# A change to a kernel

A Trainium2 kernel in Tile. Each change is traced through the code before it is run; then its result is given, and at the end why.

## The inputs

From the reference program:

~~~python
D_MODEL = 1024
BATCH = 1
SEQ = 512
DEPTH = 1
N_META = 16
D_FF = 2816
D_CONV = 512
CONV_WIDTH = 31
D_SSM = 512
SSM_GROUP = 16
N_SSM_GROUPS = D_SSM // SSM_GROUP
SSM_STATE = 64
N_BRANCHES = 2
D_IN = 2 * D_CONV + D_SSM + N_BRANCHES * D_MODEL
DT_MIN = 1e-3
DT_MAX = 1e-1
EPS = 1e-6
kernel_name = "hybrid_meta_conformer_conv_s5_gated_macaron"
~~~

The reference program's inputs, by name, type and shape:

~~~text
x: float32 [1, 512, 1024]
meta_tokens: float32 [16, 1024]
ffn1_norm: float32 [1, 1024]
ffn1_w1: float32 [1, 1024, 2816]
ffn1_w3: float32 [1, 1024, 2816]
ffn1_w2: float32 [1, 2816, 1024]
mix_norm: float32 [1, 1024]
w_in: float32 [1, 1024, 3584]
b_gate: float32 [1, 2048]
conv_dw: float32 [1, 31, 512]
conv_dw_b: float32 [1, 512]
conv_ln_g: float32 [1, 512]
conv_ln_b: float32 [1, 512]
conv_proj: float32 [1, 512, 1024]
ssm_lam_re: float32 [1, 32, 64]
ssm_lam_im: float32 [1, 32, 64]
ssm_log_dt: float32 [1, 32]
ssm_b_re: float32 [1, 32, 64, 16]
ssm_b_im: float32 [1, 32, 64, 16]
ssm_c_re: float32 [1, 32, 16, 64]
ssm_c_im: float32 [1, 32, 16, 64]
ssm_d: float32 [1, 512]
ssm_w_v: float32 [1, 512, 1024]
ssm_w_g: float32 [1, 512, 1024]
w_out: float32 [1, 1024, 1024]
ffn2_norm: float32 [1, 1024]
ffn2_w1: float32 [1, 1024, 2816]
ffn2_w3: float32 [1, 1024, 2816]
ffn2_w2: float32 [1, 2816, 1024]
final_norm: float32 [1024]
~~~

## The kernel

This version passes the check below.

~~~python
import math
from contextlib import ExitStack
import concourse.bass as bass
import concourse.tile as tile
from concourse import mybir
from concourse.masks import make_identity
from concourse._compat import with_exitstack
F32 = mybir.dt.float32
F32R = mybir.dt.float32r
I32 = mybir.dt.int32
AF = mybir.ActivationFunctionType
ALU = mybir.AluOpType
P = 128
NMETA = 16
S = 512
L = S + NMETA
D = 1024
KD = D // P
FF = 2816
CHUNKS = (8, 8, 6)
DC = 512
KC = DC // P
CW = 31
G = 32
H = 16
T = 8
C = L // T
CM = NMETA // T
CX = C - CM
HALF = L // 2
EPS = 1e-6
MAGIC = float(1.5 * 2 ** 23)
@with_exitstack
def tile_hybrid_block(
    ctx: ExitStack, tc: tile.TileContext,
    x, meta_tokens, ffn1_norm, ffn1_w1, ffn1_w3, ffn1_w2, mix_norm, w_in, b_gate,
    conv_dw, conv_dw_b, conv_ln_g, conv_ln_b, conv_proj,
    lam_re, lam_im, log_dt, b_re, b_im, c_re, c_im, d_skip, w_v, w_g, w_out,
    ffn2_norm, ffn2_w1, ffn2_w3, ffn2_w2, final_norm, out,
):
    nc = tc.nc
    x, out = x[0], out[0]
    (ffn1_norm, ffn1_w1, ffn1_w3, ffn1_w2, mix_norm, w_in, b_gate, conv_dw, conv_dw_b,
     conv_ln_g, conv_ln_b, conv_proj, lam_re, lam_im, log_dt, b_re, b_im, c_re, c_im, d_skip,
     w_v, w_g, w_out, ffn2_norm, ffn2_w1, ffn2_w3, ffn2_w2) = (
        a[0] for a in (ffn1_norm, ffn1_w1, ffn1_w3, ffn1_w2, mix_norm, w_in, b_gate, conv_dw,
                       conv_dw_b, conv_ln_g, conv_ln_b, conv_proj, lam_re, lam_im, log_dt,
                       b_re, b_im, c_re, c_im, d_skip, w_v, w_g, w_out, ffn2_norm, ffn2_w1,
                       ffn2_w3, ffn2_w2))
    V, A, PL = nc.vector, nc.scalar, nc.gpsimd
    cst = ctx.enter_context(tc.tile_pool(name="cst", bufs=1))
    hp = ctx.enter_context(tc.tile_pool(name="hp", bufs=1))
    op = ctx.enter_context(tc.tile_pool(name="op", bufs=1))
    rawp = ctx.enter_context(tc.tile_pool(name="rawp", bufs=4))
    wsp = ctx.enter_context(tc.tile_pool(name="wsp", bufs=3))
    tp = ctx.enter_context(tc.tile_pool(name="tp", bufs=2))
    rp = ctx.enter_context(tc.tile_pool(name="rp", bufs=2))
    psp = ctx.enter_context(tc.tile_pool(name="psp", bufs=3, space=bass.MemoryType.PSUM))
    psm = ctx.enter_context(tc.tile_pool(name="psm", bufs=2, space=bass.MemoryType.PSUM))
    seq = [0]
    def nm(s):
        seq[0] += 1
        return f"{s}_{seq[0]}"
    def pair():
        return psp.tile([P, 2, 512], F32, tag="pp", name=nm("pp"))
    def bank():
        return psm.tile([P, 512], F32, tag="pm", name=nm("pm"))
    def tmp():
        return tp.tile([P, L], F32, tag="t", name=nm("t"), bufs=4)
    def tmp2(tag="m", bufs=2):
        return tp.tile([P, L], F32, tag=tag, name=nm(tag), bufs=bufs)
    ident = cst.tile([P, P], F32, name="ident")
    make_identity(nc, ident)
    ones = cst.tile([P, P], F32, name="ones")
    V.memset(ones, 1.0)
    mhalf = cst.tile([P, 1], F32, name="mhalf")
    V.memset(mhalf, -0.5)
    def cols(ap, n, name):
        t = cst.tile([P, n], F32, name=name)
        A.dma_start(t, ap.rearrange("(k p) -> p k", p=P))
        return t
    h = [hp.tile([P, T, C], F32, name=f"h{k}") for k in range(KD)]
    hv = [t.rearrange("p t c -> p (t c)") for t in h]
    xh = [op.tile([P, L], F32R, tag=f"xh{k}", name=f"xh{k}") for k in range(KD)]
    xl = [op.tile([P, L], F32R, tag=f"xl{k}", name=f"xl{k}") for k in range(KD)]
    def half2(ap):
        return ap.rearrange("p (n c) -> p n c", n=2)
    def split(hi, lo, src):
        A.copy(hi, src)
        V.tensor_tensor(lo, src, hi.bitcast(F32), op=ALU.subtract)
    def load_w(ap, nk, ncol=P):
        raw = rawp.tile([P, 8 * P], F32, tag="raw", name=nm("raw"))
        n = nk * ncol
        nc.sync.dma_start(raw[:, :n].rearrange("p (k c) -> p k c", k=nk),
                          ap.rearrange("(k p) c -> p k c", p=P))
        hi = wsp.tile([P, 8 * P], F32R, tag="whi", name=nm("whi"))
        lo = wsp.tile([P, 8 * P], F32R, tag="wlo", name=nm("wlo"))
        split(hi[:, :n], lo[:, :n], raw[:, :n])
        return (hi[:, :n].rearrange("p (k c) -> p k c", k=nk),
                lo[:, :n].rearrange("p (k c) -> p k c", k=nk))
    def mm3(outs, w, mov, nk, off=0):
        wh, wl = w
        for k in range(nk):
            for j, (a, lo) in enumerate(((wh, 0), (wl, 0), (wh, 1))):
                for n, o in enumerate(outs):
                    nc.tensor.matmul(o, a[:, k, off:off + P], mov(k, n, lo),
                                     start=(k == 0 and j == 0), stop=(k == nk - 1 and j == 2))
    def operand(k, src, gcol, n):
        dh, dl = xh[k][:, :n], xl[k][:, :n]
        if len(src.shape) == 3:
            dh = dh.rearrange("p (t c) -> p t c", t=T)
            dl = dl.rearrange("p (t c) -> p t c", t=T)
        A.activation(dh, src, AF.Copy, scale=gcol)
        V.scalar_tensor_tensor(dl, src, gcol, dh.bitcast(F32), op0=ALU.mult, op1=ALU.subtract)
    class SumSq:
        def __init__(self, n):
            self.n, self.acc = n, None
        def add(self, src):
            n = self.n
            sq = tmp2("sqa", 1) if self.acc is None else tmp2("sq")
            o = sq[:, :n]
            if len(src.shape) == 3:
                o = o.rearrange("p (t c) -> p t c", t=T)
            A.activation(o, src, AF.Square)
            if self.acc is None:
                self.acc = sq
            else:
                PL.tensor_tensor(self.acc[:, :n], self.acc[:, :n], sq[:, :n], op=ALU.add)
        def rstd(self, n_mean):
            n = self.n
            nb = -(-n // P)
            ps = bank()
            rc = cst.tile([P, 2, 8], F32, tag="rc", name=nm("rc"), bufs=2)
            if n % P:
                V.memset(rc[:, 0, nb - 1:nb], 1.0)
            for b in range(nb):
                w = min(P, n - b * P)
                nc.tensor.matmul(ps[:w, b:b + 1], self.acc[:, b * P:b * P + w], ones[:, 0:1],
                                 start=True, stop=True)
                if b == n // P - 1:
                    V.tensor_scalar(rc[:, 0, :b + 1], ps[:, :b + 1], 1.0 / n_mean, EPS,
                                    op0=ALU.mult, op1=ALU.add)
                elif w < P:
                    V.tensor_scalar(rc[:w, 0, b:b + 1], ps[:w, b:b + 1], 1.0 / n_mean, EPS,
                                    op0=ALU.mult, op1=ALU.add)
            PL.tensor_tensor(rc[:, 1, :nb], rc[:, 0, :nb], mhalf.to_broadcast([P, nb]), op=ALU.pow)
            r = rp.tile([P, L], F32, tag="r", name=nm("r"))
            for b in range(nb):
                w = min(P, n - b * P)
                if b % 4 == 0:
                    ps = bank()
                nc.tensor.matmul(ps[:, (b % 4) * P:(b % 4) * P + w],
                                 rc[:w, 1, b:b + 1].to_broadcast([w, P]), ident[:w, :w],
                                 start=True, stop=True)
                if b % 4 == 3 or b == nb - 1:
                    lo = b // 4 * 512
                    m = b * P + w - lo
                    V.tensor_copy(r[:, lo:lo + m], ps[:, :m])
            return r
    def mov528(k, n, lo):
        return (xl if lo else xh)[k][:, n * HALF:(n + 1) * HALF]
    def mov512(k, n, lo):
        return (xl if lo else xh)[k][:, :S]
    def movx(k, n, lo):
        return (xl if lo else xh)[k].rearrange("p (t c) -> p t c", t=T)[:, :, CM:]
    def ffn_up(hid, w1, w3, f, r, full, hh, hl):
        cs = slice(f * P, (f + 1) * P)
        wa = load_w(w1[:, cs], KD)
        if full:
            pa = pair()
            oa = pa[:, :, :HALF]
            mm3([pa[:, 0, :HALF], pa[:, 1, :HALF]], wa, mov528, KD)
        else:
            pa = pair()
            oa = pa[:, 0, :]
            mm3([oa], wa, mov512, KD)
        wb = load_w(w3[:, cs], KD)
        if full:
            pb = pair()
            ob = pb[:, :, :HALF]
            mm3([pb[:, 0, :HALF], pb[:, 1, :HALF]], wb, mov528, KD)
        else:
            ob = pa[:, 1, :]
            mm3([ob], wb, mov512, KD)
        n = L if full else S
        vw = half2 if full else (lambda a: a)
        t1, t2 = tmp()[:, :n], tmp()[:, :n]
        rr = vw(r[:, :n])
        V.tensor_tensor(vw(t1), oa, rr, op=ALU.mult)
        A.activation(t1, t1, AF.Silu)
        V.tensor_tensor(vw(t2), ob, rr, op=ALU.mult)
        V.tensor_tensor(t2, t2, t1, op=ALU.mult)
        a = hid.tile([P, L], F32R, tag="hh", name=nm("hh"))
        b = hid.tile([P, L], F32R, tag="hl", name=nm("hl"))
        split(a[:, :n], b[:, :n], t2)
        hh.append(a)
        hl.append(b)
    GH = G * H
    kd = tc.dram_tile([H, G * (2 * T - 1) * H], F32, name="kd")
    kdv = kd.rearrange("h (g l k) -> h g l k", g=G, l=2 * T - 1)
    bd = tc.dram_tile([P, G * P], F32, name="bd")
    cd = tc.dram_tile([P, T * GH], F32, name="cd")
    ud = tc.dram_tile([DC, L], F32, name="ud")
    yd = tc.dram_tile([DC, S], F32, name="yd")
    ucol = cst.tile([P, 2, G], F32, name="ucol")
    r8 = cst.tile([P, G], F32, name="r8")
    def prepare_ssm(prep):
        sm = {}
        def small(name):
            if name not in sm:
                sm[name] = prep.tile([P, G], F32, tag="s_" + name, name="s_" + name)
            return sm[name]
        def big(tag, name):
            return prep.tile([P, GH], F32, tag=tag, name=name)
        def g3d(t):
            return t.rearrange("p (g h) -> p g h", g=G)
        sgn = small("sgn")
        V.memset(sgn[:64, 0:1], 1.0)
        V.memset(sgn[64:, 0:1], -1.0)
        sg = sgn[:, 0:1]
        nat = prep.tile([G, 3, P], F32, name="nat")
        for j in range(2):
            cs = slice(j * 64, (j + 1) * 64)
            A.dma_start(nat[:, 0, cs], lam_re)
            A.dma_start(nat[:, 1, cs], lam_im)
        ldt = prep.tile([G, 1], F32, name="ldt")
        A.dma_start(ldt, log_dt.rearrange("(g o) -> g o", o=1))
        V.memset(nat[:, 2, :], 0.0)
        V.tensor_scalar(nat[:, 2, :], nat[:, 2, :], ldt, None, op0=ALU.add)
        ps = bank()
        for j in range(3):
            nc.tensor.transpose(ps[:, j * G:(j + 1) * G], nat[:, j, :], ident[:G, :G])
        lr, li, ld = small("lr"), small("li"), small("ld")
        for j, t in enumerate((lr, li, ld)):
            V.tensor_copy(t, ps[:, j * G:(j + 1) * G])
        def ts(o, i, a, op0, b=None, op1=None):
            if op1 is None:
                V.tensor_scalar(o, i, a, None, op0=op0)
            else:
                V.tensor_scalar(o, i, a, b, op0=op0, op1=op1)
        def tt(o, a, b, op):
            V.tensor_tensor(o, a, b, op=op)
        def stt(o, a, s, b, op0, op1):
            V.scalar_tensor_tensor(o, a, s, b, op0=op0, op1=op1)
        mul, add, sub = ALU.mult, ALU.add, ALU.subtract
        nn, rr, pw = small("nn"), small("rr"), small("pw")
        ii = prep.tile([P, G], I32, name="ii")
        def exp_parts(y, em):
            ts(y, y, -87.0, ALU.max, 88.0, ALU.min)
            ts(nn, y, 1.4426950408889634, mul, MAGIC, add)
            ts(nn, nn, MAGIC, sub)
            stt(rr, nn, -0.693359375, y, mul, add)
            stt(rr, nn, 2.12194440e-4, rr, mul, add)
            cf = [1.0 / math.factorial(k) for k in range(8, 0, -1)]
            ts(em, rr, cf[0], mul)
            for c in cf[1:]:
                stt(em, em, c, rr, add, mul)
            ts(ii, nn, 127.0, add, float(2 ** 23), mul)
            V.tensor_copy(pw, ii.bitcast(F32))
        dt, ex, em, th = small("dt"), small("ex"), small("em"), small("th")
        e1 = small("e1")
        exp_parts(ld, e1)
        stt(dt, e1, 1.0, pw, add, mul)
        xx = small("xx")
        tt(xx, lr, dt, mul)
        tt(th, li, dt, mul)
        exp_parts(xx, e1)
        stt(ex, e1, 1.0, pw, add, mul)
        tt(em, e1, pw, mul)
        stt(em, pw, -1.0, em, add, add)
        ts(nn, th, 1.0 / (2 * math.pi), mul, MAGIC, add)
        ts(nn, nn, MAGIC, sub)
        stt(th, nn, -6.28125, th, mul, add)
        stt(th, nn, -1.9350051879882812e-3, th, mul, add)
        stt(th, nn, -3.0199159819567e-7, th, mul, add)
        ts(th, th, 0.5, mul)
        ts(th, th, -1.6, ALU.max, 1.6, ALU.min)
        v2, sn, cn = small("v2"), small("sn"), small("cn")
        tt(v2, th, th, mul)
        sf = [(-1) ** k / math.factorial(2 * k + 1) for k in range(7, 0, -1)]
        ts(sn, v2, sf[0], mul)
        for c in sf[1:]:
            stt(sn, sn, c, v2, add, mul)
        stt(sn, sn, 1.0, th, add, mul)
        cf = [(-1) ** k / math.factorial(2 * k) for k in range(8, 0, -1)]
        ts(cn, v2, cf[0], mul)
        for c in cf[1:]:
            stt(cn, cn, c, v2, add, mul)
        ts(cn, cn, 1.0, add)
        cm, sy, cy = small("cm"), small("sy"), small("cy")
        tt(cm, sn, sn, mul)
        ts(cm, cm, -2.0, mul)
        stt(sy, sn, 2.0, cn, mul, mul)
        ts(cy, cm, 1.0, add)
        pr = [None] + [small(f"ar{l}") for l in range(1, T + 1)]
        pi = [None] + [small(f"ai{l}") for l in range(1, T + 1)]
        tt(pr[1], ex, cy, mul)
        tt(pi[1], ex, sy, mul)
        nr, den, fr, fi, q = small("nr"), small("den"), small("fr"), small("fi"), small("q")
        tt(nr, em, cy, mul)
        tt(nr, nr, cm, add)
        tt(den, lr, lr, mul)
        tt(q, li, li, mul)
        tt(den, den, q, add)
        V.reciprocal(den, den)
        tt(fr, nr, lr, mul)
        tt(q, pi[1], li, mul)
        tt(fr, fr, q, add)
        tt(fr, fr, den, mul)
        tt(fi, pi[1], lr, mul)
        tt(q, nr, li, mul)
        tt(fi, fi, q, sub)
        tt(fi, fi, den, mul)
        def cmul(o_r, o_i, a_r, a_i, b_r, b_i):
            tt(o_r, a_r, b_r, mul)
            tt(q, a_i, b_i, mul)
            tt(o_i, a_r, b_i, mul)
            tt(den, a_i, b_r, mul)
            tt(o_r, o_r, q, sub)
            tt(o_i, o_i, den, add)
        for l in range(2, T + 1):
            cmul(pr[l], pi[l], pr[l // 2], pi[l // 2], pr[l - l // 2], pi[l - l // 2])
        tt(r8, ex, ex, mul)
        tt(r8, r8, r8, mul)
        tt(r8, r8, r8, mul)
        ts(sy, sy, sg, mul)
        tr, ti = small("nr"), small("fr2")
        cmul(tr, ti, cy, sy, cy, sy)
        cmul(cy, sy, tr, ti, tr, ti)
        cmul(ucol[:, 0, :], ucol[:, 1, :], cy, sy, cy, sy)
        def bc(t):
            return t.unsqueeze(2).to_broadcast([P, G, H])
        pb1, pb2 = big("b1", "pb1"), big("b2", "pb2")
        bre, bim = b_re.rearrange("g p h -> p g h"), b_im.rearrange("g p h -> p g h")
        A.dma_start(g3d(pb1)[:64], bre)
        A.dma_start(g3d(pb1)[64:], bim)
        A.dma_start(g3d(pb2)[:64], bim)
        A.dma_start(g3d(pb2)[64:], bre)
        ts(pb2[:64], pb2[:64], -1.0, mul)
        t1, t2 = big("b3", "bt1"), big("b4", "bt2")
        p1, p2 = big("b5", "p1"), big("b6", "p2")
        def lin(o, s1, m1, s2, m2, op, t):
            o = o if len(o.shape) == 3 else g3d(o)
            PL.tensor_tensor(g3d(t), bc(s2), g3d(m2), op=mul)
            PL.tensor_tensor(o, bc(s1), g3d(m1), op=mul)
            PL.tensor_tensor(o, o, g3d(t), op=op)
        lin(p1, fr, pb1, fi, pb2, add, t1)
        lin(p2, fr, pb2, fi, pb1, sub, t2)
        xm = prep.tile([P, G, T, H], F32, tag="q16", name="xm")
        xg = xm.rearrange("p g l h -> p g (l h)")
        V.tensor_copy(xm[:, :, 0, :], g3d(p1))
        for l in range(1, T):
            lin(xm[:, :, l, :], pr[l], p1, pi[l], p2, add, (t1, t2)[l % 2])
        cn1, cn2 = big("b1", "cn1"), big("b2", "cn2")
        n1, n2 = (t.rearrange("p (j q) -> p j q", j=4) for t in (cn1, cn2))
        cre, cim = (a.rearrange("(j g) h p -> (g h) j p", j=4) for a in (c_re, c_im))
        A.dma_start(n1[:, :, :64], cre)
        A.dma_start(n1[:, :, 64:], cim)
        A.dma_start(n2[:, :, :64], cim)
        A.dma_start(n2[:, :, 64:], cre)
        pc1, pc2 = bank(), bank()
        for j in range(4):
            nc.tensor.transpose(pc1[:, j * P:(j + 1) * P], n1[:, j, :], ident)
            nc.tensor.transpose(pc2[:, j * P:(j + 1) * P], n2[:, j, :], ident)
        q1, q2 = big("b7", "q1"), big("b8", "q2")
        V.tensor_scalar(q1, pc1, sg, None, op0=mul)
        V.tensor_scalar(q2, pc2, -1.0, None, op0=mul)
        d0, dk = small("d0"), big("b1", "dk")
        V.memset(d0, 0.0)
        A.dma_start(d0[:H, :], d_skip.rearrange("(g h) -> h g", h=H))
        PL.tensor_tensor(g3d(dk), bc(d0), ident[:, :H].unsqueeze(1).to_broadcast([P, G, H]), op=mul)
        ps = bank()
        for g in range(G):
            nc.tensor.matmul(ps[:, g * H:(g + 1) * H], xg[:, g, :], g3d(q1)[:, g, :],
                             start=True, stop=True)
        kall = big("b3", "kall")
        V.tensor_tensor(kall, ps, dk, op=add)
        zero = big("b2", "zero")
        PL.memset(zero, 0.0)
        for l in range(T - 1):
            A.dma_start(kdv[:, :, l, :], g3d(zero)[:H])
        for l in range(T):
            A.dma_start(kdv[:, :, T - 1 + l, :], g3d(kall)[l * H:(l + 1) * H])
        for q8 in range(8):
            ps = bank()
            for g in range(4):
                nc.tensor.matmul(ps[:, g * P:(g + 1) * P], xg[:, q8 * 4 + g, :], ident,
                                 start=True, stop=True)
            stg = big(("b5", "b6")[q8 % 2], nm("bst"))
            A.copy(stg, ps)
            A.dma_start(bd[:, q8 * 4 * P:(q8 + 1) * 4 * P], stg)
        cm_ = prep.tile([P, G, T, H], F32, tag="q16", name="cmat")
        for l in range(T):
            lin(cm_[:, :, l, :], pr[l + 1], q1, pi[l + 1], q2, add, (t1, t2)[l % 2])
        A.dma_start(cd, cm_.rearrange("p g l h -> p (g l h)"))
    with ExitStack() as st:
        prep = st.enter_context(tc.tile_pool(name="prep", bufs=1))
        hid = st.enter_context(tc.tile_pool(name="hid1", bufs=9))
        xta = prep.tile([P, 4, D], F32, tag="q16", name="xta")
        xt = [xta[:, k, :] for k in range(4)]
        xv = x.rearrange("(c t) d -> t c d", t=T)
        mt = prep.tile([NMETA, D], F32, name="mt")
        for k in range(4):
            for j in range(2):
                (nc.sync if j == 0 else A).dma_start(xt[k][j * 64:(j + 1) * 64, :], xv[2 * k + j])
        A.dma_start(mt, meta_tokens)
        g1 = cols(ffn1_norm, KD, "g1")
        ss = SumSq(L)
        for k in range(KD):
            ps = pair()
            ds = slice(k * P, (k + 1) * P)
            for q in range(4):
                nc.tensor.transpose(ps[:, 0, q * P:(q + 1) * P], xt[q][:, ds], ident)
            nc.tensor.transpose(ps[:, 1, :NMETA], mt[:, ds], ident[:NMETA, :NMETA])
            V.tensor_copy(h[k][:, :, CM:], ps[:, 0, :].rearrange("p (t c) -> p t c", t=T))
            V.tensor_copy(h[k][:, :, :CM].rearrange("p t c -> p c t"),
                          ps[:, 1, :NMETA].rearrange("p (c t) -> p c t", t=T))
            operand(k, hv[k], g1[:, k:k + 1], L)
            ss.add(hv[k])
        r = ss.rstd(D)
        g2 = cols(mix_norm, KD, "g2")
        g3 = cols(ffn2_norm, KD, "g3")
        bg = cols(b_gate, 2 * KD, "bg")
        dwb = cols(conv_dw_b, KC, "dwb")
        lng = cols(conv_ln_g, KC, "lng")
        lnb = cols(conv_ln_b, KC, "lnb")
        dwn = prep.tile([CW, DC], F32, name="dwn")
        A.dma_start(dwn, conv_dw)
        dwt = cst.tile([P, KC, CW], F32, name="dwt")
        ps = bank()
        for i in range(KC):
            nc.tensor.transpose(ps[:, i * CW:(i + 1) * CW], dwn[:, i * P:(i + 1) * P],
                                ident[:CW, :CW])
        V.tensor_copy(dwt.rearrange("p k w -> p (k w)"), ps[:, :KC * CW])
        f0 = 0
        ssn = SumSq(L)
        for ci, nf in enumerate(CHUNKS):
            hh, hl = [], []
            for f in range(f0, f0 + nf):
                ffn_up(hid, ffn1_w1, ffn1_w3, f, r, True, hh, hl)
            if ci == 0:
                prepare_ssm(prep)
            last = ci == len(CHUNKS) - 1
            for k in range(KD):
                w = load_w(ffn1_w2[f0 * P:(f0 + nf) * P, k * P:(k + 1) * P], nf)
                ps = pair()
                mm3([ps[:, 0, :HALF], ps[:, 1, :HALF]], w,
                    lambda q, n, lo: (hl if lo else hh)[q][:, n * HALF:(n + 1) * HALF], nf)
                V.scalar_tensor_tensor(half2(hv[k]), ps[:, :, :HALF], 0.5, half2(hv[k]),
                                       op0=ALU.mult, op1=ALU.add)
                if last:
                    operand(k, hv[k], g2[:, k:k + 1], L)
                    ssn.add(hv[k])
            f0 += nf
        r = ssn.rstd(D)
    with ExitStack() as st:
        mx = st.enter_context(tc.tile_pool(name="mx", bufs=1))
        sp = st.enter_context(tc.tile_pool(name="sp", bufs=2))
        rh = half2(r)
        rx = r.rearrange("p (t c) -> p t c", t=T)[:, :, CM:]
        def win(col):
            return load_w(w_in[:, col * P:(col + 1) * P], KD)
        def t8(ap):
            return ap.rearrange("p (t c) -> p t c", t=T)
        def proj(col):
            w = win(col)
            ps = pair()
            mm3([ps[:, 0, :HALF], ps[:, 1, :HALF]], w, mov528, KD)
            return ps[:, :, :HALF]
        sa, sz, ub = {}, {}, {}
        et = []
        def ssm_tables(i):
            e = mx.tile([P, 2, 8, C], F32, tag=f"e{i}", name=f"e{i}")
            cur = sp.tile([P, 2, 8], F32, tag="cur", name=nm("cur"))
            ec, es = e[:, 0], e[:, 1]
            PL.tensor_copy(cur, ucol[:, :, i * 8:(i + 1) * 8])
            PL.memset(ec[:, :, 0:1], 1.0)
            PL.memset(es[:, :, 0:1], 0.0)
            m = 1
            while m < C:
                n = min(m, C - m)
                w = sp.tile([P, 8 * 32], F32, tag="tw", name=nm("tw"), bufs=1)
                w2 = w[:, :8 * n].rearrange("p (g c) -> p g c", g=8)
                def cb(j):
                    return cur[:, j, :].unsqueeze(2).to_broadcast([P, 8, n])
                PL.tensor_tensor(ec[:, :, m:m + n], ec[:, :, :n], cb(0), op=ALU.mult)
                PL.tensor_tensor(w2, es[:, :, :n], cb(1), op=ALU.mult)
                PL.tensor_tensor(ec[:, :, m:m + n], ec[:, :, m:m + n], w2, op=ALU.subtract)
                PL.tensor_tensor(es[:, :, m:m + n], es[:, :, :n], cb(0), op=ALU.mult)
                PL.tensor_tensor(w2, ec[:, :, :n], cb(1), op=ALU.mult)
                PL.tensor_tensor(es[:, :, m:m + n], es[:, :, m:m + n], w2, op=ALU.add)
                m *= 2
                if m < C:
                    w3 = sp.tile([P, 16], F32, tag="tw3", name=nm("tw3"), bufs=1).rearrange("p (a g) -> p a g", a=2)
                    PL.tensor_tensor(w3[:, 0], cur[:, 1], cur[:, 1], op=ALU.mult)
                    PL.tensor_tensor(w3[:, 1], cur[:, 0], cur[:, 1], op=ALU.mult)
                    PL.tensor_tensor(cur[:, 0], cur[:, 0], cur[:, 0], op=ALU.mult)
                    PL.tensor_tensor(cur[:, 0], cur[:, 0], w3[:, 0], op=ALU.subtract)
                    PL.tensor_scalar(cur[:, 1], w3[:, 1], 2.0, None, op0=ALU.mult)
            et.append(e)
        def ssm_in(i):
            ps = proj(8 + i)
            u = tmp2()
            V.tensor_tensor(half2(u), ps, rh, op=ALU.mult)
            A.dma_start(ud[i * P:(i + 1) * P, :], u)
            ut = sp.tile([P, 8, C], F32, tag="u", name=nm("u"))
            for lag in range(T):
                t = T - 1 - lag
                A.dma_start(ut[lag * H:(lag + 1) * H],
                            ud[i * P:(i + 1) * P, t * C:(t + 1) * C]
                            .rearrange("(g h) c -> h g c", h=H))
            ub[i] = ut
        def swap(dst, src):
            A.dma_start(dst[:64], src[64:])
            A.dma_start(dst[64:], src[:64])
        def f2(t):
            return t.rearrange("p g c -> p (g c)")
        def ssm_state(i):
            raw = rawp.tile([P, 8 * P], F32, tag="raw", name=nm("bm"))
            nc.sync.dma_start(raw, bd[:, i * 8 * P:(i + 1) * 8 * P])
            pb = [bank(), bank()]
            for g in range(8):
                nc.tensor.matmul(pb[g // 4][:, (g % 4) * C:(g % 4 + 1) * C],
                                 raw[:, g * P:(g + 1) * P], ub[i][:, g, :], start=True, stop=True)
            a = sp.tile([P, 8, C], F32, tag="a", name=nm("a"))
            b = sp.tile([P, 8, C], F32, tag="b", name=nm("b"))
            ec, es = et[i][:, 0], et[i][:, 1]
            for j in range(2):
                A.copy(f2(a)[:, j * HALF:(j + 1) * HALF], pb[j][:, :HALF])
            swap(b, a)
            PL.tensor_tensor(a, a, ec, op=ALU.mult)
            V.tensor_tensor(b, b, es, op=ALU.mult)
            V.tensor_tensor(a, a, b, op=ALU.add)
            z = sp.tile([P, 8, C], F32, tag="a", name=nm("z"))
            for g in range(8):
                gi = i * 8 + g
                V.tensor_tensor_scan(z[:, g, :], r8[:, gi:gi + 1].to_broadcast([P, C]), a[:, g, :],
                                     0.0, op0=ALU.mult, op1=ALU.add)
            b = sp.tile([P, 8, C], F32, tag="b", name=nm("zb"))
            swap(b, z)
            s = sp.tile([P, 8, C + 1], F32, tag="s", name=nm("s"))
            PL.memset(s[:, :, 0:1], 0.0)
            PL.tensor_tensor(z, z, ec, op=ALU.mult)
            V.tensor_tensor(b, b, es, op=ALU.mult)
            V.tensor_tensor(s[:, :, 1:], z, b, op=ALU.subtract)
            sa[i] = s
        def ssm_out(i):
            tr = rawp.tile([P, 8 * P], F32, tag="raw", name=nm("tm"))
            cr = rawp.tile([P, 8 * P], F32, tag="raw", name=nm("cm"))
            for lag in range(T):
                nc.sync.dma_start(tr[lag * H:(lag + 1) * H].rearrange("p (g k) -> p g k", g=8),
                                  kdv[:, i * 8:(i + 1) * 8, lag:lag + T, :]
                                  .rearrange("h g l k -> h g (l k)"))
            nc.sync.dma_start(cr, cd[:, i * 8 * P:(i + 1) * 8 * P])
            pb = [bank(), bank()]
            for g in range(8):
                o = pb[g // 4][:, (g % 4) * CX:(g % 4 + 1) * CX]
                nc.tensor.matmul(o, tr[:, g * P:(g + 1) * P], ub[i][:, g, CM:], start=True, stop=False)
                nc.tensor.matmul(o, cr[:, g * P:(g + 1) * P], sa[i][:, g, CM:C], start=False, stop=True)
            y = tmp2()[:, :S]
            for j in range(2):
                A.activation(y[:, j * 4 * CX:(j + 1) * 4 * CX], pb[j][:, :4 * CX],
                             AF.Gelu_apprx_tanh)
            y3 = y.rearrange("p (g c) -> p g c", g=8)
            for t in range(T):
                A.dma_start(yd[i * P:(i + 1) * P, t * CX:(t + 1) * CX]
                            .rearrange("(g h) c -> h g c", h=H), y3[t * H:(t + 1) * H])
            yf = tmp2()[:, :S]
            nc.sync.dma_start(yf, yd[i * P:(i + 1) * P, :])
            yy = mx.tile([P, 2, 8 * C], F32R, tag=f"e{i}", name=f"yy{i}")
            yh, yl = yy[:, 0, :S], yy[:, 1, :S]
            split(yh, yl, yf)
            return yh, yl
        zt, acc = {}, {}
        def conv_in(i):
            pv, pg = proj(i), proj(KC + i)
            z = mx.tile([P, 2 * T - 1, C + 2], F32, tag=f"z{i}", name=f"z{i}")
            PL.memset(z[:, :, 0:2], 0.0)
            PL.memset(z[:, :T - 1, 2:3], 0.0)
            a, b = tmp(), tmp()
            V.tensor_tensor(half2(a), pg, rh, op=ALU.mult)
            A.activation(a, a, AF.Sigmoid)
            V.tensor_tensor(half2(b), pv, rh, op=ALU.mult)
            V.tensor_tensor(z[:, T - 1:, 2:], t8(a), t8(b), op=ALU.mult)
            PL.tensor_copy(z[:, :T - 1, 3:], z[:, T:, 2:C + 1])
            zt[i] = z
            acc[i] = mx.tile([P, S], F32, tag=f"acc{i}", name=f"acc{i}")
        def tap(i, j):
            q, m = divmod(j, T)
            src = zt[i][:, T - 1 - m:2 * T - 1 - m, 4 - q:4 - q + CX]
            w = dwt[:, i, CW - 1 - j:CW - j]
            o = t8(acc[i])
            if j == 0:
                A.activation(o, src, AF.Identity, bias=dwb[:, i:i + 1], scale=w)
            elif i == KC - 1:
                p = sp.tile([P, S], F32, tag="tp3", name=nm("tp3"), bufs=1)
                A.activation(t8(p), src, AF.Copy, scale=w)
                PL.tensor_tensor(acc[i], acc[i], p, op=ALU.add)
            else:
                V.scalar_tensor_tensor(o, src, w, o, op0=ALU.mult, op1=ALU.add)
        taps = [(i, j) for i in range(KC - 1) for j in range(CW)]
        taps3 = [(KC - 1, j) for j in range(CW)]
        def some_taps(n):
            for _ in range(min(n, len(taps))):
                tap(*taps.pop(0))
            for _ in range(min((n + 2) // 3, len(taps3))):
                tap(*taps3.pop(0))
        gate = {}
        def gates(u):
            ps = pair()
            for j in range(2):
                w = win(12 + u + j)
                mm3([ps[:, j, :]], w, movx, KD)
                gt = mx.tile([P, S], F32, tag=f"g{u + j}", name=f"g{u + j}")
                V.tensor_tensor(t8(gt), t8(ps[:, j, :]), rx, op=ALU.mult)
                A.activation(gt, gt, AF.Sigmoid, bias=bg[:, u + j:u + j + 1])
                gate[u + j] = gt
        yhl = {}
        for i in range(4):
            ssm_tables(i)
        for i in range(2):
            ssm_in(i)
        conv_in(0)
        ssm_state(0)
        ssm_in(2)
        conv_in(1)
        ssm_state(1)
        yhl[0] = ssm_out(0)
        ssm_in(3)
        conv_in(2)
        ssm_state(2)
        yhl[1] = ssm_out(1)
        conv_in(3)
        ssm_state(3)
        yhl[2] = ssm_out(2)
        gates(0)
        some_taps(8)
        yhl[3] = ssm_out(3)
        for u in range(2, 16, 2):
            gates(u)
            some_taps(8)
        def w512(w, d):
            return load_w(w[:, d * P:(d + 2) * P], KC, 2 * P)
        for d in range(0, KD, 2):
            wv_, wg_ = w512(w_v, d), w512(w_g, d)
            for j in range(2):
                ps = pair()
                my = lambda k, n, lo: yhl[k][lo]
                mm3([ps[:, 0, :]], wg_, my, KC, j * P)
                mm3([ps[:, 1, :]], wv_, my, KC, j * P)
                a = tmp()[:, :S]
                A.activation(a, ps[:, 0, :], AF.Sigmoid)
                V.tensor_tensor(a, ps[:, 1, :], a, op=ALU.mult)
                gt = gate[KD + d + j]
                PL.tensor_tensor(gt, gt, a, op=ALU.mult)
                some_taps(6)
        some_taps(len(taps) * 3 + 100)
        sm_ = tmp2()[:, :S]
        V.tensor_tensor(sm_, acc[0], acc[1], op=ALU.add)
        V.tensor_tensor(sm_, sm_, acc[2], op=ALU.add)
        V.tensor_tensor(sm_, sm_, acc[3], op=ALU.add)
        ps = bank()
        nc.tensor.matmul(ps, ones, sm_, start=True, stop=True)
        mean = tmp2()[:, :S]
        A.mul(mean, ps, 1.0 / DC)
        sq = SumSq(S)
        for i in range(KC):
            V.tensor_tensor(acc[i], acc[i], mean, op=ALU.subtract)
            sq.add(acc[i])
        rc = sq.rstd(DC)[:, :S]
        chl = {}
        for i in range(KC):
            V.tensor_tensor(acc[i], acc[i], rc, op=ALU.mult)
            A.activation(acc[i], acc[i], AF.Silu, bias=lnb[:, i:i + 1], scale=lng[:, i:i + 1])
            zz = mx.tile([P, 2, S], F32R, tag=f"z{i}", name=f"zz{i}")
            split(zz[:, 0, :], zz[:, 1, :], acc[i])
            chl[i] = zz
        mh = {}
        for d in range(0, KD, 2):
            wc_ = w512(conv_proj, d)
            ps = pair()
            for j in range(2):
                mm3([ps[:, j, :]], wc_, lambda k, n, lo: chl[k][:, lo, :], KC, j * P)
                a = tmp()[:, :S]
                V.tensor_tensor(a, ps[:, j, :], gate[d + j], op=ALU.mult)
                PL.tensor_tensor(a, a, gate[KD + d + j], op=ALU.add)
                m0 = mx.tile([P, S], F32R, tag=f"g{d + j}", name=f"mh{d + j}")
                m1 = mx.tile([P, S], F32R, tag=f"g{KD + d + j}", name=f"ml{d + j}")
                split(m0, m1, a)
                mh[d + j] = (m0, m1)
        ssn = SumSq(S)
        for d in range(KD):
            w = load_w(w_out[:, d * P:(d + 1) * P], KD)
            ps = pair()
            mm3([ps[:, 0, :]], w, lambda k, n, lo: mh[k][lo], KD)
            V.tensor_tensor(h[d][:, :, CM:], h[d][:, :, CM:], t8(ps[:, 0, :]), op=ALU.add)
            operand(d, h[d][:, :, CM:], g3[:, d:d + 1], S)
            ssn.add(h[d][:, :, CM:])
        r = ssn.rstd(D)
    with ExitStack() as st:
        fin = st.enter_context(tc.tile_pool(name="fin", bufs=1))
        hid = st.enter_context(tc.tile_pool(name="hid2", bufs=8))
        id2 = fin.tile([P, P], F32, name="id2")
        V.tensor_scalar(id2, ident, 2.0, None, op0=ALU.mult)
        gfb = fin.tile([P, D], F32, name="gfb")
        A.dma_start(gfb, final_norm.rearrange("(o d) -> o d", o=1).broadcast_to([P, D]))
        f0 = 0
        hd = {}
        for ci, nf in enumerate(CHUNKS):
            hh, hl = [], []
            for f in range(f0, f0 + nf):
                ffn_up(hid, ffn2_w1, ffn2_w3, f, r, False, hh, hl)
            if ci == len(CHUNKS) - 1:
                break
            for k in range(0, KD, 2):
                ps = pair()
                for j in range(2):
                    w = load_w(ffn2_w2[f0 * P:(f0 + nf) * P, (k + j) * P:(k + j + 1) * P], nf)
                    mm3([ps[:, j, :]], w, lambda q, n, lo: (hl if lo else hh)[q][:, :S], nf)
                    if ci == 0:
                        hx = fin.tile([P, S], F32, name=f"hx{k + j}")
                        hd[k + j] = hx
                        V.scalar_tensor_tensor(t8(hx), t8(ps[:, j, :]), 0.5, h[k + j][:, :, CM:],
                                               op0=ALU.mult, op1=ALU.add)
                    else:
                        hx = hd[k + j]
                        V.scalar_tensor_tensor(hx, ps[:, j, :], 0.5, hx, op0=ALU.mult, op1=ALU.add)
            f0 += nf
        wts = []
        for q in range(nf):
            raw = rawp.tile([P, 8 * P], F32, tag="raw", name=nm("raw"))
            nc.sync.dma_start(raw, ffn2_w2[(f0 + q) * P:(f0 + q + 1) * P, :])
            if q < 3:
                a = fin.tile([P, D], F32R, name=f"fh{q}")
                b = fin.tile([P, D], F32R, name=f"fl{q}")
            else:
                a = wsp.tile([P, 8 * P], F32R, tag="whi", name=nm("whi"))
                b = wsp.tile([P, 8 * P], F32R, tag="wlo", name=nm("wlo"))
            split(a, b, raw)
            wts.append((a, b))
        ov = out.rearrange("(c t) d -> t c d", t=T)
        for m in range(4):
            ps = pair()
            for j in range(2):
                for q in range(4):
                    k = 4 * j + q
                    nc.tensor.matmul(ps[:, j, q * P:(q + 1) * P], hd[k][:, m * P:(m + 1) * P], id2,
                                     start=(q == 0), stop=False)
            for q in range(nf):
                tk = slice(m * P, (m + 1) * P)
                for jj, (a, b) in enumerate(((hh[q], 0), (hh[q], 1), (hl[q], 0))):
                    for j in range(2):
                        nc.tensor.matmul(ps[:, j, :], a[:, tk], wts[q][b][:, j * 512:(j + 1) * 512],
                                         start=False, stop=(q == nf - 1 and jj == 2))
            ssq = fin.tile([P, 2], F32, tag="ssq", name=nm("ssq"), bufs=2)
            rs = fin.tile([P, 2], F32, tag="rs", name=nm("rs"), bufs=2)
            jk = tmp()[:, :S]
            for j in range(2):
                A.activation(jk, ps[:, j, :], AF.Square, accum_out=ssq[:, j:j + 1])
            V.tensor_tensor(rs[:, 0:1], ssq[:, 0:1], ssq[:, 1:2], op=ALU.add)
            V.tensor_scalar(rs[:, 0:1], rs[:, 0:1], 1.0 / D, 4 * EPS, op0=ALU.mult, op1=ALU.add)
            PL.tensor_tensor(rs[:, 1:2], rs[:, 0:1], mhalf, op=ALU.pow)
            o = rawp.tile([P, 8 * P], F32, tag="raw", name=nm("o"))
            for j in range(2):
                V.scalar_tensor_tensor(o[:, j * 512:(j + 1) * 512], ps[:, j, :], rs[:, 1:2],
                                       gfb[:, j * 512:(j + 1) * 512], op0=ALU.mult, op1=ALU.mult)
            for j in range(2):
                (nc.sync if j == 0 else A).dma_start(ov[2 * m + j], o[j * 64:(j + 1) * 64, :])
_INS = ["x", "meta_tokens", "ffn1_norm", "ffn1_w1", "ffn1_w3", "ffn1_w2", "mix_norm", "w_in",
        "b_gate", "conv_dw", "conv_dw_b", "conv_ln_g", "conv_ln_b", "conv_proj", "ssm_lam_re",
        "ssm_lam_im", "ssm_log_dt", "ssm_b_re", "ssm_b_im", "ssm_c_re", "ssm_c_im", "ssm_d",
        "ssm_w_v", "ssm_w_g", "w_out", "ffn2_norm", "ffn2_w1", "ffn2_w3", "ffn2_w2", "final_norm"]
def kernel(**inputs):
    import numpy as _np
    import concourse.bacc as _bacc
    import concourse.tile as _tile
    from concourse import mybir as _mybir
    from concourse.bass_utils import run_bass_kernel_spmd as _run
    nc = _bacc.Bacc("TRN2", target_bir_lowering=False, num_devices=1)
    arrays, args = {}, []
    for name in _INS:
        a = _np.ascontiguousarray(inputs[name])
        arrays[f"in_{name}_dram"] = a
        args.append(nc.dram_tensor(f"in_{name}_dram", a.shape, _mybir.dt.from_np(a.dtype), kind="ExternalInput").ap())
    args.append(nc.dram_tensor("out_0_dram", (1, S, D), _mybir.dt.float32, kind="ExternalOutput").ap())
    with _tile.TileContext(nc, schedule_with_timeline_sim=True) as tc:
        tile_hybrid_block(tc, *args)
    r = _run(nc, [arrays], core_ids=[0])
    return r.results[0]["out_0_dram"]
~~~

## The check

Each version is built for the chip and then run in the instruction-level simulator with its race detector on. The run must end, and the outputs must be finite and agree with the reference within bounds. A version can fail by a data race, a semaphore race, a deadlock, NaN or inf, wrong values, a read of memory that it has not written, or a refusal by the build. The simulator fills memory that was never written with NaN and refuses most reads of bytes that still belong to an earlier tile. Tile gives a tile its slot at its first write; tiles of one tag take their slots in the order in which the code first writes them, while other ready work may be reordered; a deadlock over slots is found when the kernel is built.

## Change 1, to the kernel above

~~~diff
--- before.py
+++ after.py
@@ -52,7 +52,7 @@
     hp = ctx.enter_context(tc.tile_pool(name="hp", bufs=1))
     op = ctx.enter_context(tc.tile_pool(name="op", bufs=1))
     rawp = ctx.enter_context(tc.tile_pool(name="rawp", bufs=4))
-    wsp = ctx.enter_context(tc.tile_pool(name="wsp", bufs=3))
+    wsp = ctx.enter_context(tc.tile_pool(name="wsp", bufs=4))
     tp = ctx.enter_context(tc.tile_pool(name="tp", bufs=2))
     rp = ctx.enter_context(tc.tile_pool(name="rp", bufs=2))
     psp = ctx.enter_context(tc.tile_pool(name="psp", bufs=3, space=bass.MemoryType.PSUM))
@@ -163,9 +163,9 @@
         return (xl if lo else xh)[k][:, :S]
     def movx(k, n, lo):
         return (xl if lo else xh)[k].rearrange("p (t c) -> p t c", t=T)[:, :, CM:]
-    def ffn_up(hid, w1, w3, f, r, full, hh, hl):
+    def ffn_up(hid, w1, w3, f, r, full, hh, hl, pre=None):
         cs = slice(f * P, (f + 1) * P)
-        wa = load_w(w1[:, cs], KD)
+        wa = pre[0] if pre else load_w(w1[:, cs], KD)
         if full:
             pa = pair()
             oa = pa[:, :, :HALF]
@@ -174,7 +174,7 @@
             pa = pair()
             oa = pa[:, 0, :]
             mm3([oa], wa, mov512, KD)
-        wb = load_w(w3[:, cs], KD)
+        wb = pre[1] if pre else load_w(w3[:, cs], KD)
         if full:
             pb = pair()
             ob = pb[:, :, :HALF]
@@ -369,26 +369,29 @@
         V.memset(d0, 0.0)
         A.dma_start(d0[:H, :], d_skip.rearrange("(g h) -> h g", h=H))
         PL.tensor_tensor(g3d(dk), bc(d0), ident[:, :H].unsqueeze(1).to_broadcast([P, G, H]), op=mul)
-        ps = bank()
-        for g in range(G):
-            nc.tensor.matmul(ps[:, g * H:(g + 1) * H], xg[:, g, :], g3d(q1)[:, g, :],
-                             start=True, stop=True)
-        kall = big("b3", "kall")
-        V.tensor_tensor(kall, ps, dk, op=add)
+        iq = []
+        for j in range(2):
+            t = prep.tile([P, 3, P + H], F32, name=f"iq{j}")
+            PL.tensor_copy(t[:, :, :P], ident.unsqueeze(1).to_broadcast([P, 3, P]))
+            iq.append(t)
+        for g0 in range(0, G, 3):
+            n = min(3, G - g0)
+            ps = bank()[:, :3 * (P + H)].rearrange("p (g q) -> p g q", g=3)
+            t = iq[g0 // 3 % 2]
+            PL.tensor_copy(t[:, :n, P:], g3d(q1)[:, g0:g0 + n, :])
+            for g in range(n):
+                nc.tensor.matmul(ps[:, g, :], xg[:, g0 + g, :], t[:, g, :], start=True, stop=True)
+            V.tensor_tensor(g3d(dk)[:, g0:g0 + n, :], ps[:, :n, P:], g3d(dk)[:, g0:g0 + n, :],
+                            op=add)
+            stg = big(("b5", "b6")[g0 // 3 % 2], nm("bst"))[:, :n * P]
+            A.copy(stg.rearrange("p (g q) -> p g q", g=n), ps[:, :n, :P])
+            A.dma_start(bd[:, g0 * P:(g0 + n) * P], stg)
         zero = big("b2", "zero")
         PL.memset(zero, 0.0)
         for l in range(T - 1):
             A.dma_start(kdv[:, :, l, :], g3d(zero)[:H])
         for l in range(T):
-            A.dma_start(kdv[:, :, T - 1 + l, :], g3d(kall)[l * H:(l + 1) * H])
-        for q8 in range(8):
-            ps = bank()
-            for g in range(4):
-                nc.tensor.matmul(ps[:, g * P:(g + 1) * P], xg[:, q8 * 4 + g, :], ident,
-                                 start=True, stop=True)
-            stg = big(("b5", "b6")[q8 % 2], nm("bst"))
-            A.copy(stg, ps)
-            A.dma_start(bd[:, q8 * 4 * P:(q8 + 1) * 4 * P], stg)
+            A.dma_start(kdv[:, :, T - 1 + l, :], g3d(dk)[l * H:(l + 1) * H])
         cm_ = prep.tile([P, G, T, H], F32, tag="q16", name="cmat")
         for l in range(T):
             lin(cm_[:, :, l, :], pr[l + 1], q1, pi[l + 1], q2, add, (t1, t2)[l % 2])
@@ -396,28 +399,31 @@
     with ExitStack() as st:
         prep = st.enter_context(tc.tile_pool(name="prep", bufs=1))
         hid = st.enter_context(tc.tile_pool(name="hid1", bufs=9))
+        g1 = cols(ffn1_norm, KD, "g1")
+        mt = rawp.tile([P, 8 * P], F32, tag="raw", name="mt")[:NMETA, :]
+        A.dma_start(mt, meta_tokens)
+        warm = cst.tile([P, 1], F32, name="warm")
+        A.activation(warm, mhalf, AF.Silu)
         xta = prep.tile([P, 4, D], F32, tag="q16", name="xta")
-        xt = [xta[:, k, :] for k in range(4)]
         xv = x.rearrange("(c t) d -> t c d", t=T)
-        mt = prep.tile([NMETA, D], F32, name="mt")
-        for k in range(4):
-            for j in range(2):
-                (nc.sync if j == 0 else A).dma_start(xt[k][j * 64:(j + 1) * 64, :], xv[2 * k + j])
-        A.dma_start(mt, meta_tokens)
-        g1 = cols(ffn1_norm, KD, "g1")
+        first = None
+        for hf in range(2):
+            cs = slice(hf * 512, (hf + 1) * 512)
+            for k in range(4):
+                for j in range(2):
+                    (nc.sync if j == 0 else A).dma_start(xta[j * 64:(j + 1) * 64, k, cs],
+                                                         xv[2 * k + j][:, cs])
         ss = SumSq(L)
         for k in range(KD):
             ps = pair()
             ds = slice(k * P, (k + 1) * P)
             for q in range(4):
-                nc.tensor.transpose(ps[:, 0, q * P:(q + 1) * P], xt[q][:, ds], ident)
+                nc.tensor.transpose(ps[:, 0, q * P:(q + 1) * P], xta[:, q, ds], ident)
             nc.tensor.transpose(ps[:, 1, :NMETA], mt[:, ds], ident[:NMETA, :NMETA])
             V.tensor_copy(h[k][:, :, CM:], ps[:, 0, :].rearrange("p (t c) -> p t c", t=T))
             V.tensor_copy(h[k][:, :, :CM].rearrange("p t c -> p c t"),
                           ps[:, 1, :NMETA].rearrange("p (c t) -> p c t", t=T))
             operand(k, hv[k], g1[:, k:k + 1], L)
-            ss.add(hv[k])
-        r = ss.rstd(D)
         g2 = cols(mix_norm, KD, "g2")
         g3 = cols(ffn2_norm, KD, "g3")
         bg = cols(b_gate, 2 * KD, "bg")
@@ -432,12 +438,16 @@
             nc.tensor.transpose(ps[:, i * CW:(i + 1) * CW], dwn[:, i * P:(i + 1) * P],
                                 ident[:CW, :CW])
         V.tensor_copy(dwt.rearrange("p k w -> p (k w)"), ps[:, :KC * CW])
+        up = [load_w(w[:, :P], KD) for w in (ffn1_w1, ffn1_w3)]
+        for k in range(KD):
+            ss.add(hv[k])
+        r = ss.rstd(D)
         f0 = 0
         ssn = SumSq(L)
         for ci, nf in enumerate(CHUNKS):
             hh, hl = [], []
             for f in range(f0, f0 + nf):
-                ffn_up(hid, ffn1_w1, ffn1_w3, f, r, True, hh, hl)
+                ffn_up(hid, ffn1_w1, ffn1_w3, f, r, True, hh, hl, up if f == 0 else None)
             if ci == 0:
                 prepare_ssm(prep)
             last = ci == len(CHUNKS) - 1
@@ -605,21 +615,27 @@
                 tap(*taps.pop(0))
             for _ in range(min((n + 2) // 3, len(taps3))):
                 tap(*taps3.pop(0))
-        gate = {}
-        def gates(u):
+        def gates(us, tags):
             ps = pair()
-            for j in range(2):
-                w = win(12 + u + j)
+            res = []
+            for j, u in enumerate(us):
+                w = win(12 + u)
                 mm3([ps[:, j, :]], w, movx, KD)
-                gt = mx.tile([P, S], F32, tag=f"g{u + j}", name=f"g{u + j}")
+                gt = mx.tile([P, S], F32, tag=tags[j], name=nm("gate"))
                 V.tensor_tensor(t8(gt), t8(ps[:, j, :]), rx, op=ALU.mult)
-                A.activation(gt, gt, AF.Sigmoid, bias=bg[:, u + j:u + j + 1])
-                gate[u + j] = gt
+                A.activation(gt, gt, AF.Sigmoid, bias=bg[:, u:u + 1])
+                res.append(gt)
+            return res
+        def w512(w, d):
+            return load_w(w[:, d * P:(d + 2) * P], KC, 2 * P)
         yhl = {}
+        gs = []
+        def gates_s(d):
+            gs.extend(gates((KD + d, KD + d + 1), (f"gs{d}", f"gs{d + 1}")))
         for i in range(4):
             ssm_tables(i)
-        for i in range(2):
-            ssm_in(i)
+        ssm_in(0)
+        ssm_in(1)
         conv_in(0)
         ssm_state(0)
         ssm_in(2)
@@ -633,14 +649,12 @@
         conv_in(3)
         ssm_state(3)
         yhl[2] = ssm_out(2)
-        gates(0)
-        some_taps(8)
+        gates_s(0)
+        some_taps(9)
         yhl[3] = ssm_out(3)
-        for u in range(2, 16, 2):
-            gates(u)
-            some_taps(8)
-        def w512(w, d):
-            return load_w(w[:, d * P:(d + 2) * P], KC, 2 * P)
+        for d in range(2, KD, 2):
+            gates_s(d)
+            some_taps(9)
         for d in range(0, KD, 2):
             wv_, wg_ = w512(w_v, d), w512(w_g, d)
             for j in range(2):
@@ -651,9 +665,9 @@
                 a = tmp()[:, :S]
                 A.activation(a, ps[:, 0, :], AF.Sigmoid)
                 V.tensor_tensor(a, ps[:, 1, :], a, op=ALU.mult)
-                gt = gate[KD + d + j]
-                PL.tensor_tensor(gt, gt, a, op=ALU.mult)
+                PL.tensor_tensor(gs[d + j], gs[d + j], a, op=ALU.mult)
                 some_taps(6)
+        gc = gates((0, 1), ("gc0", "gc1"))
         some_taps(len(taps) * 3 + 100)
         sm_ = tmp2()[:, :S]
         V.tensor_tensor(sm_, acc[0], acc[1], op=ALU.add)
@@ -676,16 +690,19 @@
             split(zz[:, 0, :], zz[:, 1, :], acc[i])
             chl[i] = zz
         mh = {}
+        ml = [mx.tile([P, 2, 8 * C], F32R, tag=f"e{i}", name=f"ml{i}") for i in range(4)]
         for d in range(0, KD, 2):
+            if d:
+                gc = gates((d, d + 1), ("gc0", "gc1"))
             wc_ = w512(conv_proj, d)
             ps = pair()
             for j in range(2):
                 mm3([ps[:, j, :]], wc_, lambda k, n, lo: chl[k][:, lo, :], KC, j * P)
                 a = tmp()[:, :S]
-                V.tensor_tensor(a, ps[:, j, :], gate[d + j], op=ALU.mult)
-                PL.tensor_tensor(a, a, gate[KD + d + j], op=ALU.add)
-                m0 = mx.tile([P, S], F32R, tag=f"g{d + j}", name=f"mh{d + j}")
-                m1 = mx.tile([P, S], F32R, tag=f"g{KD + d + j}", name=f"ml{d + j}")
+                V.tensor_tensor(a, ps[:, j, :], gc[j], op=ALU.mult)
+                PL.tensor_tensor(a, a, gs[d + j], op=ALU.add)
+                m0 = mx.tile([P, S], F32R, tag=f"gs{d + j}", name=f"mh{d + j}")
+                m1 = ml[d // 2][:, j, :S]
                 split(m0, m1, a)
                 mh[d + j] = (m0, m1)
         ssn = SumSq(S)
@@ -746,26 +763,28 @@
                     k = 4 * j + q
                     nc.tensor.matmul(ps[:, j, q * P:(q + 1) * P], hd[k][:, m * P:(m + 1) * P], id2,
                                      start=(q == 0), stop=False)
-            for q in range(nf):
-                tk = slice(m * P, (m + 1) * P)
-                for jj, (a, b) in enumerate(((hh[q], 0), (hh[q], 1), (hl[q], 0))):
-                    for j in range(2):
+            tk = slice(m * P, (m + 1) * P)
+            for j in range(2):
+                for q in range(nf):
+                    for jj, (a, b) in enumerate(((hh[q], 0), (hh[q], 1), (hl[q], 0))):
                         nc.tensor.matmul(ps[:, j, :], a[:, tk], wts[q][b][:, j * 512:(j + 1) * 512],
                                          start=False, stop=(q == nf - 1 and jj == 2))
             ssq = fin.tile([P, 2], F32, tag="ssq", name=nm("ssq"), bufs=2)
             rs = fin.tile([P, 2], F32, tag="rs", name=nm("rs"), bufs=2)
-            jk = tmp()[:, :S]
+            o = rawp.tile([P, 8 * P], F32, tag="raw", name=nm("o"))
+            oh = [o[:, j * 512:(j + 1) * 512] for j in range(2)]
             for j in range(2):
-                A.activation(jk, ps[:, j, :], AF.Square, accum_out=ssq[:, j:j + 1])
+                A.activation(tmp()[:, :S], ps[:, j, :], AF.Square, accum_out=ssq[:, j:j + 1])
+                V.tensor_tensor(oh[j], ps[:, j, :], gfb[:, j * 512:(j + 1) * 512], op=ALU.mult)
             V.tensor_tensor(rs[:, 0:1], ssq[:, 0:1], ssq[:, 1:2], op=ALU.add)
             V.tensor_scalar(rs[:, 0:1], rs[:, 0:1], 1.0 / D, 4 * EPS, op0=ALU.mult, op1=ALU.add)
             PL.tensor_tensor(rs[:, 1:2], rs[:, 0:1], mhalf, op=ALU.pow)
-            o = rawp.tile([P, 8 * P], F32, tag="raw", name=nm("o"))
+            V.tensor_scalar(oh[0], oh[0], rs[:, 1:2], None, op0=ALU.mult)
+            A.activation(oh[1], oh[1], AF.Copy, scale=rs[:, 1:2])
             for j in range(2):
-                V.scalar_tensor_tensor(o[:, j * 512:(j + 1) * 512], ps[:, j, :], rs[:, 1:2],
-                                       gfb[:, j * 512:(j + 1) * 512], op0=ALU.mult, op1=ALU.mult)
-            for j in range(2):
-                (nc.sync if j == 0 else A).dma_start(ov[2 * m + j], o[j * 64:(j + 1) * 64, :])
+                for t in range(2):
+                    (nc.sync if t == 0 else A).dma_start(
+                        ov[2 * m + t][:, j * 512:(j + 1) * 512], oh[j][t * 64:(t + 1) * 64, :])
 _INS = ["x", "meta_tokens", "ffn1_norm", "ffn1_w1", "ffn1_w3", "ffn1_w2", "mix_norm", "w_in",
         "b_gate", "conv_dw", "conv_dw_b", "conv_ln_g", "conv_ln_b", "conv_proj", "ssm_lam_re",
         "ssm_lam_im", "ssm_log_dt", "ssm_b_re", "ssm_b_im", "ssm_c_re", "ssm_c_im", "ssm_d",
~~~

### Trace

1. The hunks in the diff's order:
   - `wsp` goes from 3 to 4 bufs (tags `whi`, `wlo`).
   - `ffn_up` takes an optional `pre` pair of weights.
   - `prepare_ssm`: `iq0`/`iq1` are new, 11 trips replace the K matmul and the `q8` loop, and `dk` replaces `kall`.
   - Prologue: `mt` moves to tag `raw`, `warm` is new, `xta` is loaded by column halves, and `ss.add` moves after the `up` loads.
   - `gates` returns a list, with tags `gs0..7`, `gc0`, `gc1`.
   - Tap counts change from 8 to 9.
   - `ml` tiles go under `e{i}`, `mh` under `gs{d+j}`.
   - Final stage: matmul order, output scaling and stores.

2. Space, in bytes per partition.
   - Common pools: `cst` about 2368, `hp` 8·2112 = 16896, `op` 33792, `rawp` 16384, `wsp` 4·2·4096 = 32768, `tp` 9·2112 = 19008, `rp` 4224. Sum 125440.
   - First phase: 42 small tags 5376, `b1..b8` 16384, `nat` 1536, `ldt` 32, `ii` 128, `q16` 16384, `dwn` 2048, `iq` 3456. That is 45344, and `hid1` adds 38016. Total 208800.
   - Second phase: `e` 16896, `z` 16384, `acc` 8192, `gs`+`gc` 20480, `sp` 20224. Total 207616.
   - Third phase: `fin` 45696, `hid2` 33792. Total 204928.
   - The Trainium skill's SBUF page gives about 208 KiB, 212992. The old second phase, 117216 + 74240 + 20224 = 211680, already built, and every new total is below it.

3. Do `iq0` and `iq1` share one slot, both being assigned to `t`? `cols` also assigns to `t` many times in a bufs=1 pool and all its results live on, so the given name is the tag. There are two slots of 1728 bytes.

4. The merged loop.
   - Trip `g0=0`: n=3, `ps` is `bank()[:, :432]` viewed as [P,3,144], 1728 of 2048 bytes, so one bank. `t[:, :3, P:]` receives q1 of groups 0..2. Each matmul has K=128, M=128, N=144. Columns 0..127 are `xg` transposed and columns 128..143 are xg.T @ q1.
   - Trip `g0=15`: index 5, `iq1`, groups 15..17, `bd` columns 1920..2303.
   - Last trip `g0=30`: n=2, and only `ps[:, :2]` is written and read. `bd` ends at column 4096, so all 32 groups are covered.
   - Each `start=True` clears bits in the bank, but no group continues after another opens, so completed data stays.

5. Who writes `iq` before its first read? `PL.tensor_copy(t[:, :, :P], ident.unsqueeze(1)...)` fills the identity part, and the per-trip copy fills `P:` for n groups. Both touch SBUF only, which GpSimd may access. Reuse two trips later is a write after the matmul's read of the same tile, which Tile orders.

6. `dk` was `d0 * ident[:, :H]` over the whole tile. Each trip adds its slice in place, with one PSUM input and one SBUF input on VectorE, which is legal. The sum equals the old `kall`. Do the `kdv` stores see all slices? They read `g3d(dk)[l*H:(l+1)*H]` after the loop and depend on all eleven adds.

7. Slots in prep: could the new staging wait on itself? `stg` under `b5`/`b6` needs `p1`/`p2` gone, and their last reads are the `lin` calls into `xm`. `b3` now has no second tenant, so `t1` may live to the `cmat` loop. `cmat` under `q16` waits for the matmuls reading `xg`, which wait only on banks emptied by V and A. No cycle. V and A both read each `ps` bank; the PSUM page calls simultaneous reads a collision, but Tile serializes two engines on one bank.

8. Prologue. `mt` is a 16-partition slice of a raw tile, fully filled by DMA [16,1024] and read by the transposes as `mt[:, ds]`. `xta[j*64:(j+1)*64, k, cs]` and `xv[2*k + j][:, cs]` are both [64,512]; two halves times eight blocks cover everything. `warm` reads `mhalf`, already written, and has no reader. `up` takes two of four `whi`/`wlo` slots and two raw slots beside `mt`. Only f=0 uses it, in the order w1, w3. `ss.add(hv[k])` runs later, but `h` changes first in the ffn1 w2 loop, so the norm is unchanged.

9. Gate indices. `gates_s(d)` gives u = 8+d, 9+d, with columns 20..27 of 28 and bias `bg[:, u]`, appended so that `gs[d + j]` equals the old `gate[KD + d + j]`. `gc` covers u = d, d+1, columns 12..19. At d=0 the early call serves; at d=2, 4, 6 new tiles take `gc0`/`gc1` once the multiply by `gc[j]` has read the previous ones.

10. The late gates read `xh`/`xl` through `movx` and `rx`. Are these overwritten by then? `operand(d, ...)` first writes them in the w_out loop, after d=6. For tag `r`, bufs=2: slot 0 had the ffn1 value, slot 1 holds the live r, and `rc` takes slot 0. The next r is made after w_out, so `rx` survives.

11. Reused slots. `mh` under `gs{d+j}` is written by `split` from `a`, which already contains the read of `gs[d + j]`, the last one. `ml[i]` under `e{i}` follows `yy{i}`, last read by the w_v/w_g matmuls. Both are 4224 bytes. Halves j=0 and 1 of each `ml` are written as `[:, j, :S]` and read at exactly that extent.

12. Taps: 93 in `taps`; 4·9 + 8·6 = 84, remainder 9. In `taps3`, 4·3 + 8·2 = 28 of 31. The final call drains both before `sm_`, so nothing is skipped.

13. Final stage. The identity matmuls open each bank with q=0; q=1..3 meet clear bits and overwrite. Then bank 0 takes its 18 products and bank 1 its 18, each stopping at q=5, jj=2. ScalarE may read bank 0 while TensorE fills bank 1, a different bank. `oh[j]` = ps·gfb, then times `rs[:, 1:2]` on V for half 0 and on A for half 1, the same product as before. Stores send partitions t·64.. to `ov[2*m + t]` for each column half, four per m, covering the row. The two square outputs are separate `t` tiles among four.

14. Forecast: no fault was met. The riskiest new access is the late gate's read of `xh`, `xl` and `rx` after `rc` has been made; it is closed by `rp` having two bufs and by `operand(d, h[d][:, :, CM:], ...)` coming only after the gate loop. The remaining doubt is space, where the largest total, 208800, is below a total that built.

Verdict before the run: it passes the check (chance of passing: 92 in 100).

### Result

The version passed the check.

## Why change 1 passed

A near version deadlocked:

~~~text
DeadlockException: Deadlock detected!
Tile whi_746_7130 (needed by I-7132, InstTensorCopy from kernel.py::89) is waiting for a slot of tag 'whi' of pool 'wsp' (bufs=4); all of that tag's slots are held by whi_724_6976, whi_731_7020, whi_735_7053, whi_739_7086.
Tile raw_764_7271 (needed by I-7272, InstDMACopy from kernel.py::94) is waiting for a slot of tag 'raw' of pool 'rawp' (bufs=4); all of that tag's slots are held by raw_745_7128, raw_749_7161, raw_753_7194, raw_760_7238.
Tile r_721_6943 (needed by I-6949, InstTensorCopy from kernel.py::158) is waiting for a slot of tag 'r' of pool 'rp' (bufs=1); all of that tag's slots are held by r_418_4651.
[cut]
~~~

From that version to this one:

~~~diff
--- before.py
+++ after.py
@@ -55,5 +55,5 @@
     wsp = ctx.enter_context(tc.tile_pool(name="wsp", bufs=4))
     tp = ctx.enter_context(tc.tile_pool(name="tp", bufs=2))
-    rp = ctx.enter_context(tc.tile_pool(name="rp", bufs=1))
+    rp = ctx.enter_context(tc.tile_pool(name="rp", bufs=2))
     psp = ctx.enter_context(tc.tile_pool(name="psp", bufs=3, space=bass.MemoryType.PSUM))
     psm = ctx.enter_context(tc.tile_pool(name="psm", bufs=2, space=bass.MemoryType.PSUM))
@@ -401,5 +401,5 @@
         hid = st.enter_context(tc.tile_pool(name="hid1", bufs=9))
         g1 = cols(ffn1_norm, KD, "g1")
-        mt = prep.tile([NMETA, D], F32, name="mt")
+        mt = rawp.tile([P, 8 * P], F32, tag="raw", name="mt")[:NMETA, :]
         A.dma_start(mt, meta_tokens)
         warm = cst.tile([P, 1], F32, name="warm")
~~~

The riskiest place is the late gates. `gates((d, d + 1), ("gc0", "gc1"))` for d = 2, 4, 6 reads `rx`, a view of the mixer's `r`, after `rc = sq.rstd(DC)[:, :S]` has made another tile of tag `r`. Those reads cannot all move ahead of `rc`. A new `gc0`/`gc1` tile needs the previous one released by the multiply with `gc[j]`, which waits for matmuls on `chl`, and `chl` is scaled by `rc`.

With `rp` at bufs=1 this closes a cycle. `rc` needs the slot of the mixer's `r`; that slot needs the late gates; the late gates need `rc`. The message prints the first link: `r_721_6943`, needed by an InstTensorCopy, waits for the slot held by `r_418_4651`. These are likely `rc` and the mixer's `r`. The `whi` and `raw` waits are likely consequences, since the `whi` holders, numbered 724 to 739, were named after `r_721`.

`rp = ctx.enter_context(tc.tile_pool(name="rp", bufs=2))` cuts the cycle. `rc` takes the slot of the spent ffn1 `r`, and `rx` keeps its own until the last gate. The next `r` comes after w_out. The deciding rule, that a tile waits for a slot of its tag until a holder is released, comes from the message; the order of reads comes from the code.

On a chip. No chip run of this version is shown, and a pass in the simulator leaves that open.

The trace in hindsight. The forecast was right. Step 10 decided it: it assigns the slots of tag `r` and lets `rx` survive beside `rc`; step 14 names that access as the riskiest. It did not spell out the cycle that one slot would make, but the protecting line is the right one.

Step 7 is false in "which wait only on banks emptied by V and A". The matmuls also read `t`, so they wait for `PL.tensor_copy(t[:, :n, P:], g3d(q1)[:, g0:g0 + n, :])` and the identity fill, and for `xm`. No cycle follows, because `q1` is ready before the loop.

The space totals recount to 208800, 207616 and 204928 bytes, and the pass settles the doubt over space. It also settles the tag guess of step 3 as far as the build and values go.

To carry over. When a read of a rotating tile is moved behind the creation of a later tile of the same tag, check that the pool holds both, and whether the moved reader itself depends on the later tile.
